# A change to a kernel

A Trainium2 kernel in raw Bass. Each change is traced through the code before it is run; then its result is given, and at the end why.

## The inputs

From the reference program:

~~~python
D_MODEL = 1024
BATCH = 1
SEQ = 512
DEPTH = 1
GRID_W = 64
HEAD_DIM = 64
ATTN_HEADS = 8
ATTN_KV_HEADS = 2
ATTN_GROUP = ATTN_HEADS // ATTN_KV_HEADS
ROPE_THETA = 10000.0
Q_BLOCK = 128
HGRN_HEADS = 8
HGRN_KEY_DIM = 64
HGRN_VAL_DIM = 64
HGRN_CHUNK = 32
ATTN_WIDTH = ATTN_HEADS * HEAD_DIM
KV_WIDTH = ATTN_KV_HEADS * HEAD_DIM
HGRN_KW = HGRN_HEADS * HGRN_KEY_DIM
HGRN_VW = HGRN_HEADS * HGRN_VAL_DIM
D_FF = 2816
NORM_EPS = 1e-6
IN_SPLITS = (ATTN_WIDTH, KV_WIDTH, KV_WIDTH, HGRN_KW, HGRN_KW, HGRN_KW, HGRN_VW, HGRN_VW, D_MODEL, D_MODEL)
IN_WIDTH = 3 * KV_WIDTH + ATTN_WIDTH - KV_WIDTH + 3 * HGRN_KW + 2 * HGRN_VW + 2 * D_MODEL
kernel_name = "hybrid_gqa_axial_hgrn2_macaron"
_drawn_inputs = setup_inputs
def setup_inputs(seed: int = 0) -> dict:
    key = jax.random.key(seed)
    ks = jax.random.split(key, 20)
    f32 = jnp.float32
    def w(k, shape, fan_in):
        return jax.random.normal(k, shape, f32) * (fan_in ** -0.5)
    def gain(k, shape):
        return 1.0 + 0.02 * jax.random.normal(k, shape, f32)
    return {
        "x": jax.random.normal(ks[0], (BATCH, SEQ, D_MODEL), f32),
        "ffn1_norm_g": gain(ks[1], (DEPTH, D_MODEL)),
        "ffn1_w_gate": w(ks[2], (DEPTH, D_MODEL, D_FF), D_MODEL),
        "ffn1_w_up": w(ks[3], (DEPTH, D_MODEL, D_FF), D_MODEL),
        "ffn1_w_down": w(ks[4], (DEPTH, D_FF, D_MODEL), D_FF),
        "mix_norm_g": gain(ks[5], (DEPTH, D_MODEL)),
        "w_in": w(ks[6], (DEPTH, D_MODEL, IN_WIDTH), D_MODEL),
        "q_norm_g": gain(ks[7], (DEPTH, HEAD_DIM)),
        "k_norm_g": gain(ks[8], (DEPTH, HEAD_DIM)),
        "hgrn_lb_logits": 0.1 * jax.random.normal(ks[9], (2, DEPTH + 1, HGRN_KW), f32),
        "hgrn_out_norm_g": gain(ks[10], (DEPTH, HGRN_VW)),
        "w_branch_attn": w(ks[11], (DEPTH, ATTN_WIDTH, D_MODEL), ATTN_WIDTH),
        "w_branch_hgrn": w(ks[12], (DEPTH, HGRN_VW, D_MODEL), HGRN_VW),
        "w_out": w(ks[13], (DEPTH, D_MODEL, D_MODEL), D_MODEL),
        "ffn2_norm_g": gain(ks[14], (DEPTH, D_MODEL)),
        "ffn2_w_gate": w(ks[15], (DEPTH, D_MODEL, D_FF), D_MODEL),
        "ffn2_w_up": w(ks[16], (DEPTH, D_MODEL, D_FF), D_MODEL),
        "ffn2_w_down": w(ks[17], (DEPTH, D_FF, D_MODEL), D_FF),
        "final_norm_g": gain(ks[18], (D_MODEL,)),
    }
def setup_inputs(seed=0):
    import zlib
    import numpy as np
    out = dict(_drawn_inputs(seed))
    spreads = {}
    factors = {'ffn1_norm_g': 5.869,
     'mix_norm_g': 5.759,
     'q_norm_g': 8.0,
     'k_norm_g': 8.0,
     'hgrn_lb_logits': 8.0,
     'hgrn_out_norm_g': 8.0,
     'ffn2_norm_g': 7.548,
     'final_norm_g': 2.91}
    for name, (base, spread) in spreads.items():
        noise = np.random.default_rng([zlib.crc32(name.encode()), seed]).standard_normal(out[name].shape)
        drawn = base * np.exp(spread * noise) if base else spread * noise
        out[name] = __import__('jax').numpy.asarray(drawn.astype(out[name].dtype))
    for name, factor in factors.items():
        out[name] = (out[name] * factor).astype(out[name].dtype)
    return out
~~~

## The kernel

This version passes the check below. Parts that the changes do not touch are left out, as marked.

~~~python
from contextlib import ExitStack
import numpy as np
import concourse.bass as bass
from concourse import mybir
F32 = mybir.dt.float32
F32R = mybir.dt.float32r
I32 = mybir.dt.int32
U32 = mybir.dt.uint32
ALU = mybir.AluOpType
ACT = mybir.ActivationFunctionType
AX = mybir.AxisListType
P = 128
D, S, FF = 1024, 512, 2816
HD = 64
NH, NKV = 8, 2
HH = 8
CHUNK = 32
SUPER = 2 * CHUNK
NSUP = S // SUPER
EPS = 1e-6
ROOT_D = D ** -0.5
KT = D // P
FT = FF // P
ST = S // P
# ... lines 25 to 27 left out
PAIRS = HH // 2
# ... lines 29 to 40 left out
V_TILES = {i: w for w, i in enumerate(i for i, (kind, _) in enumerate(PROJ) if kind in ("av", "hi"))}
# ... lines 42 to 48 left out
TILES = 2 * PAIRS
SCRATCH = 2048
ITEMS = 4 * ST
MIX_CONSTS = [("cos", S), ("sin", S), ("keep", S), ("mask", 2 * P), ("head_mean", P)]
MIX_COLS = sum(w for _, w in MIX_CONSTS)
def build(nc, xT_in, up1, down1, proj, gates, branch, wout, up2, down2, mix_const, small_const, gains, gain_row, lb_logits, x_spill, out):
    with ExitStack() as ctx:
        def sb(name, shape, dt=F32):
            return ctx.enter_context(nc.sbuf_tensor(name, shape, dt))
        def sem(name):
            return ctx.enter_context(nc.semaphore(name))
# ... lines 60 to 67 left out
        neg_max, prob_sum = sb("neg_max", [P, ITEMS, 2]), sb("prob_sum", [P, ITEMS, 2])
        inv_sum = sb("inv_sum", [P, ITEMS, 2])
        tok_sum = sb("tok_sum", [P, ST, 2])
        tok_b, tok_v, tok_y, tok_t = (sb(n, [P, ST]) for n in ("tok_b", "tok_v", "tok_y", "tok_t"))
# ... lines 72 to 77 stand in the diff
        w_hi, w_lo = sb("w_hi", [P, W_SLOTS, DW], F32R), sb("w_lo", [P, W_SLOTS, DW], F32R)
        rs = sb("rs", [P, S])
        sq_sum = sb("sq_sum", [P, S])
        sq = sb("sq", [P, S])
        REGION = 110 * 1024
        region_at = nc.sbuf_base
        sb("region", [P, REGION // 4])
        assert big_at % LINE == 0 and region_at % LINE == 0
        ffn_words = 2 * FT * S
        def at(name, kib, shape, dt=F32):
            n = 4 * int(np.prod(shape[1:]))
            assert kib * 1024 + n <= REGION, name
            return nc.alloc_sbuf_tensor_at(name, shape, dt, offset=region_at + int(kib * 1024))
        assert ffn_words * 4 <= 88 * 1024
        g_hi, g_lo = at("g_hi", 0, [P, FT, S], F32R), at("g_lo", 44, [P, FT, S], F32R)
        rs_t = at("rs_t", 94, [P, S])
        gn, sg, un = at("gn", 88, [P, S]), at("sg", 90, [P, S]), at("un", 92, [P, S])
        x_tok = at("x_tok", 94, [P, ST, D])
        out_gain = xT[:, 0:2, :].rearrange("p a b -> p (a b)")
        forget = at("forget", 0, [P, HH, S])
        yb = at("yb", 0, [P, 2 * PAIRS, S], F32R)
        ya_hi, ya_lo = at("ya_hi", 16, [P, 4, S], F32R), at("ya_lo", 24, [P, 4, S], F32R)
        hq, hgate = at("hq", 32, [P, 4, S]), at("hgate", 40, [P, 4, S])
        v_h = at("v_h", 48, [P, ST, S])
        consts = at("consts", 56, [P, MIX_COLS])
        c = {}
        col = 0
        for name, width in MIX_CONSTS:
            c[name] = consts[:, col:col + width]
            col += width
# ... lines 108 to 114 stand in the diff
        k_twice, k_low = at("k_twice", 95, [P, 2, S], F32R), at("k_low", 107, [P, S], F32R)
# ... lines 116 to 121 stand in the diff
        k_sc = [at("k_sc0", 70, [P, S]), at("k_sc1", 72, [P, S])]
        q_sc, k_end = at("q_sc", 74, [P, S]), at("k_end", 76, [P, S])
        k_nat = [at("k_nat0", 80, [P, ST, P]), at("k_nat1", 88, [P, ST, P])]
        kq_far = at("kq_far", 82, [P, NSUP, 2, CHUNK])
        state = [at("state0", 84, [P, HD, NSUP]), at("state1", 86, [P, HD, NSUP])]
        sc_m = [at("sc_m0", 96, [P, 2, S]), at("sc_m1", 100, [P, 2, S])]
        decay = [at("decay0", 104, [P, S])[:], at("decay1", 106, [P, S])[:]]
        spare = at("spare", 108, [P, 1, S])
        o_ms, o_rs = at("o_ms", 92, [P, S]), at("o_rs", 94, [P, S])
        o_t = at("o_t", 56, [P, S])
        o_u = at("o_u", 58, [P, S])
        m_hi, m_lo = at("m_hi", 66, [P, KT, S], F32R), at("m_lo", 48, [P, KT, S], F32R)
# ... lines 134 to 136 left out
        ps = ctx.enter_context(nc.psum_tensor("ps", [P, 8, S], F32))
        UP_BANKS, RES_BANKS, MEAN_BANK, Y_BANKS = (0, 2), 4, 6, (6, 7)
        XT_BANKS, TOK_BANKS = (4, 5, 7), (4, 0)
# ... lines 140 to 144 left out
        hh_done, h_done, mean_done = sem("hh_done"), sem("h_done"), sem("mean_done")
        rv_done, rln_done, ry_done, rs_done = sem("rv_done"), sem("rln_done"), sem("ry_done"), sem("rs_done")
        gate_read, up_read, sig_done = sem("gate_read"), sem("up_read"), sem("sig_done")
        prod_done, act_done, ghi_done, glo_done = sem("prod_done"), sem("act_done"), sem("ghi_done"), sem("glo_done")
        dve_seq, act_seq, pool_seq = sem("dve_seq"), sem("act_seq"), sem("pool_seq")
        lb_loaded, lb_exp, lb_ready = sem("lb_loaded"), sem("lb_exp"), sem("lb_ready")
# ... lines 151 to 157 stand in the diff
        s_done, nm_done, p_done, pt_done = sem("s_done"), sem("nm_done"), sem("p_done"), sem("pt_done")
        pta_done, ptb_done, pv_done = sem("pta_done"), sem("ptb_done"), sem("pv_done")
        inv_done, pn_done, yahi_done, yalo_done = sem("inv_done"), sem("pn_done"), sem("yahi_done"), sem("yalo_done")
# ... lines 161 to 170 left out
        ocp_done, pad_zeroed = sem("ocp_done"), sem("pad_zeroed")
# ... lines 172 to 174 left out
        spilled, x_back, sgate_done = sem("spilled"), sem("x_back"), sem("sgate_done")
# ... lines 176 to 185 left out
        head_rows = (slice(0, HD), slice(HD, P))
# ... lines 187 to 189 left out
        def _(sp):
            def x_part(n):
                sp.dma_start(xT[:, n, :], xT_in[:, n, :]).then_inc(x_loaded[n], 16)
            def weight_part(i, h):
                part = slice(PART * h, PART * (h + 1))
# ... lines 195 to 211 left out
            for name, count, width in STREAMS:
                if name == "proj":
                    for i in range(count):
                        if 8 <= i <= 12:
                            m = i - 8
                            sp.wait_ge(qn_done, m + 1)
                            if m >= 2:
                                sp.wait_ge(rope_done, m - 1)
                            for at_row in range(0, P, 32):
                                sp.dma_start(q_swap[m % 2][at_row:at_row + 32, :],
                                             qk[at_row ^ 32:(at_row ^ 32) + 32, m, :]).then_inc(qswap_done[m % 2], 16)
# ... lines 223 to 230 left out
            for t in range(ST):
                if t < ST - 1:
# ... lines 233 to 236 left out
            sp.wait_ge(out_stored, 16 * 2 * ST)
        @block.gpsimd
        def _(pool):
            nc.gpsimd.memset(g_lo[:, 0, :].bitcast(F32), 0.0).then_inc(warm_ready, 1)
            def accumulate(first, a):
# ... lines 242 to 244 left out
                else:
                    pool.wait_ge(sum_done, a)
                    nc.gpsimd.tensor_tensor(sq_sum[:], sq_sum[:], sq[:], ALU.add).then_inc(sum_done, 1)
# ... lines 248 to 251 left out
            for m in range(5):
                pool.wait_ge(qn_done, m + 1)
                if m >= 2:
                    pool.wait_ge(rope_done, m - 1)
                nc.gpsimd.tensor_tensor(q_cos[:, m % 2, :], qk[:, m, :], c["cos"], ALU.mult).then_inc(cos_done, 1)
            pool.wait_ge(s_done, 2 * ITEMS)
# ... lines 258 to 262 left out
            def to_end(u):
# ... lines 264 to 269 left out
                if u == 0:
                    pool.wait_ge(pt_done, 2 * ITEMS)
# ... lines 272 to 287 left out
                pool.wait_ge(k_done, u + 1)
                nc.gpsimd.tensor_tensor(k_end[:], k_end[:], k_in[u % 2][:], ALU.mult).then_inc(ke_done, 1)
            def gate_outputs(t):
# ... lines 291 to 298 stand in the diff
            to_end(0)
# ... lines 300 to 308 stand in the diff
                key_to_end(u + 1)
                if u and u % 2 == 0:
                    gate_outputs(u // 2 - 1)
                if u + 2 < TILES:
                    to_end(u + 2)
            gate_outputs(PAIRS - 1)
# ... lines 315 to 318 left out
            for t in range(ST):
# ... lines 320 to 322 left out
        def _(act):
# ... lines 324 to 332 left out
            def split_hi(cst, it=0, width=None):
# ... lines 334 to 339 left out
                A(w_hi[:, cst % 4, 0:width], raw[:, cst % 2, 0:width], ACT.Copy).then_inc(hi_done, 1)
            def x_tile(r, it, q, split):
# ... lines 342 to 345 left out
                A(sq[:], xT[:, n, :], ACT.Square).then_inc(sq_done, 1)
                if split:
                    A(h_hi[:, n, :], xT[:, n, :], ACT.Copy,
                      scale=gain[:, bass.ds(8 * r + n, 1)]).then_inc(hh_done, 1)
            def x_to_tokens(groups):
                for g in groups:
                    act.wait_ge(xt_done, g + 1)
                    A(x_tok[:, g // 2, S * (g % 2):S * (g % 2 + 1)], ps[:, XT_BANKS[g % 3], :], ACT.Copy).then_inc(xtok_done, 1)
            def down_tokens():
# ... lines 355 to 358 left out
                for t in range(ST):
                    act.wait_ge(res_done, t + 1)
                    A(xT[:, 2 + t, :], x_tok[:, t, 0:S], ACT.Square, scale=ROOT_D, accum_out=tok_sum[:, t, 0:1]).then_inc(tsq_done, 1)
                    for u in range(FT // 2 + 3 * t, min(FT, FT // 2 + 3 * t + 3)):
                        split_hi(base + u + AHEAD)
                for t in range(ST):
                    act.wait_ge(res_done, ST + t + 1)
                    A((xT[:, 6, :], xT[:, 7, :], sq[:], sq_sum[:])[t], x_tok[:, t, S:D], ACT.Square, scale=ROOT_D,
# ... lines 367 to 369 left out
                    act.wait_ge(tsq_done, ST + t + 1)
# ... lines 371 to 375 left out
                    A(x_tok[:, t, 0:S], x_tok[:, t, 0:S], ACT.Copy, scale=tok_y[:, t:t + 1]).then_inc(out_act, 1)
                act.wait_ge(out_act, ST)
                act.dma_start(out[ST - 1, :, 0:S], x_tok[:, ST - 1, 0:S]).then_inc(out_stored, 16)
            def rms_estimate(m):
                act.wait_ge(mean_done, m + 1)
                A(sq[:], ps[:, MEAN_BANK, :], ACT.Copy, scale=1.0 / D, bias=EPS).then_inc(rv_done, 1)
# ... lines 382 to 385 left out
            def ffn(k):
                base, f0 = BASE[f"up{k}"], FT * (k - 1)
                def up_body(it, first=False, groups=()):
                    for q in range(2):
# ... lines 390 to 400 left out
                        A(g_hi[:, 2 * it + q, :], un[:], ACT.Copy).then_inc(ghi_done, 1)
# ... lines 402 to 426 left out
            def first_parts(h):
                part = slice(PART * h, PART * (h + 1))
                for i in range(FIRST_UNITS):
                    act.wait_ge(raw_loaded[i] if h == PARTS - 1 else part_loaded[h][i], 16)
                    A(w_hi[:, i, part], raw[:, i, part], ACT.Copy).then_inc(first_hi, 1)
            first_parts(0)
            act.wait_ge(const_loaded, 16)
            for n in range(KT):
                act.wait_ge(x_loaded[n], 16)
                A(h_hi[:, n, :], xT[:, n, :], ACT.Copy, scale=gain[:, n:n + 1]).then_inc(hh_done, 1)
                if n in PART_BEHIND:
                    first_parts(PART_BEHIND.index(n) + 1)
            for n in range(KT):
                if n >= 3:
                    act.wait_ge(sum_done, n - 1)
                A((sq, un)[n % 2][:] if n else sq_sum[:], xT[:, n, :], ACT.Square).then_inc(sq_done, 1)
                if n == 2:
                    split_hi(2)
# ... lines 445 to 453 stand in the diff
                    for copy in head_rows:
                        A(k_twice[copy, a, :], qk[rows, 0, :], ACT.Copy).then_inc(khi_done, 1)
            def query_hi(t):
                act.wait_ge(rope_done, t + 2)
                if t >= 2:
                    act.wait_ge(s_done, 8 * (t - 1))
                for a, rows in enumerate(head_rows):
                    A(q_parts[t % 2][rows, a, :], qk[rows, 1 + t, :], ACT.Copy).then_inc(qhi_done, 1)
# ... lines 462 to 467 left out
                      accum_out=prob_sum[:, q, a:a + 1]).then_inc(p_done, 1)
            def normalize_probs(q):
                act.wait_ge(inv_done, q + 1)
# ... lines 471 to 477 stand in the diff
                for j in range(HH):
                    A(forget[:, j, :], forget[:, j, :], ACT.Sigmoid).then_inc(fs_done, 1)
                    if j >= 4:
# ... lines 481 to 485 left out
            act.dma_start(x_spill, xT[:]).then_inc(spilled, 16)
            nc.scalar.preload_act_table_set("natural_log_exp_and_others")
            base = BASE["proj"]
            for i, (kind, t) in enumerate(PROJ):
# ... lines 490 to 492 left out
                if 3 <= i <= 7:
# ... lines 494 to 496 left out
                        act.wait_ge(qn_done, m)
                    A(q_ms[:], ps[:, 4, :], ACT.Copy, bias=EPS).then_inc(qeps_done, 1)
                    act.wait_ge(qeps_done, m + 1)
# ... lines 500 to 505 stand in the diff
                    query_hi(QUERY_AT.index(i))
                if 0 <= i - FIRST_ITEM - 1 < ITEMS:
# ... lines 508 to 512 left out
                if kind in ("ak", "aq"):
# ... lines 514 to 517 left out
                    A(q_sq[:], qk[:, m, :], ACT.Square).then_inc(qsq_done, 1)
                w = V_TILES.get(i - 1)
                if w is not None:
                    act.wait_ge(vt_done, w + 1)
                    vt = ps[:, 7, :].rearrange("p (a b) -> p a b", b=P)
                    A(v_a[:] if w == 0 else v_h[:, :, P * (w - 1):P * w], vt, ACT.Copy).then_inc(vn_done, 1)
# ... lines 524 to 528 left out
                if 0 <= q < ITEMS:
                    exp_scores(q)
            gate_base = BASE["gates"]
            def log_f(u):
# ... lines 533 to 535 left out
                else:
                    act.wait_ge(s_done, 2 * ITEMS)
                act.wait_ge(fs_done, u + 1)
                A(k_in[u % 2][:], forget[:, u, :], ACT.Identity, bias=one_minus_lb[:, u:u + 1],
                  scale=lb_minus_one[:, u:u + 1]).then_inc(k_done, 1)
                A(forget[:, u, :], forget[:, u, :], ACT.Ln, bias=lb[:, u:u + 1], scale=one_minus_lb[:, u:u + 1]).then_inc(lf_done, 1)
# ... lines 542 to 548 stand in the diff
                b, first, end = b_cum[u % 2], (1, 0)[u % 2], (SUPER - 1, 0)[u % 2]
                A(q_sc[:], k_sc[u % 2][:], ACT.Exp).then_inc(e1_done, 1)
                act.wait_ge(fd_done, u + 1)
# ... lines 552 to 558 left out
                n = slice(first, first + NSUP - 1)
                ends = b[:].rearrange("p (n c) -> p n c", c=SUPER)[:, n, end]
                A(decay[u % 2].rearrange("p (e n) -> p e n", n=NSUP)[:, :, n],
                  ends.unsqueeze(1).to_broadcast([P, HD, NSUP - 1]), ACT.Exp).then_inc(e5_done, 1)
                act.wait_ge(e5_done, u + 1)
                A(b[:], b[:], ACT.Exp).then_inc(e4_done, 1)
            def norm_exp(t):
                act.wait_ge(oms_done, t + 1)
                A(o_ms[:], ps[:, 6, :], ACT.Copy, bias=EPS).then_inc(oeps_done, 1)
# ... lines 568 to 572 left out
                A(o_u[:], o_rs[:], ACT.Square).then_inc(oy_done, 1)
            def yb_hi(t):
                act.wait_ge(on_done, t + 1)
                A(yb[:, 2 * t, :], o_u[:], ACT.Copy).then_inc(ybhi_done, 1)
            def keys_to_sbuf(u):
# ... lines 578 to 582 left out
                for b, tokens in enumerate(head_rows):
                    A(k_nat[b][tokens, :, :].rearrange("p j c -> p (j c)"), ps[tokens, 6, :], ACT.Copy).then_inc(kn_done, 1)
            def outputs_to_sbuf(t):
# ... lines 586 to 588 left out
                for a, rows in enumerate(head_rows):
                    out = o_t[rows, :].rearrange("p (j b c) -> p j b c", b=2, c=P)
                    for b, from_rows in enumerate(head_rows):
                        A(out[:, :, b, :], ps[from_rows, 7, 2 * P * a:2 * P * (a + 1)].rearrange("p (j c) -> p j c", c=P),
                          ACT.Copy).then_inc(ocp_done, 1)
                act.wait_ge(ocp_done, 4 * t + 4)
                A(o_ms[:], o_t[:], ACT.Square).then_inc(osq_done, 1)
# ... lines 596 to 629 left out
            for n in range(KT):
# ... lines 631 to 636 left out
                A(m_hi[:, n, :], gate_at[2 * n], ACT.Copy).then_inc(mhi_done, 1)
                if n == 4:
                    act.wait_ge(mlo_done, 4)
                    act.wait_ge(spilled, 16)
# ... lines 641 to 652 left out
        def _(dve):
            V = nc.vector
            seq = [0]
            def link(ins):
                seq[0] += 1
                ins.then_inc(dve_seq, 1)
                dve.wait_ge(dve_seq, seq[0])
            def tt(out, a, b, op):
                return V.tensor_tensor(out, a, b, op)
            def stt(out, a, s, b, op0, op1):
                return V.scalar_tensor_tensor(out, a, s, b, op0, op1)
# ... lines 664 to 671 left out
            def newton(y, v, tmp):
                link(tt(tmp, y, y, ALU.mult))
                link(stt(tmp, tmp, -0.5, v, ALU.mult, ALU.mult))
                return stt(y, tmp, 1.5, y, ALU.add, ALU.mult)
            def rms_factor(m):
# ... lines 677 to 679 left out
                stt(rs[:], rs_t[:], 1.5, rs[:], ALU.add, ALU.mult).then_inc(rs_done, 1)
# ... lines 681 to 686 left out
            def residual(r, it, q, done, factor):
                n = 2 * it + q
                dve.wait_ge(unit_done, done)
                stt(xT[:, n, :], ps[:, RES_BANKS + q % 2, :], factor, xT[:, n, :], ALU.mult, ALU.add).then_inc(x_done, 1)
            def token_residual(t, half):
                out = x_tok[:, t, S * half:S * (half + 1)]
                stt(out, ps[:, TOK_BANKS[half] + t, :], 0.5, out, ALU.mult, ALU.add).then_inc(res_done, 1)
            def down_tokens():
# ... lines 695 to 697 left out
                dve.wait_ge(xtok_done, 2 * ST)
# ... lines 699 to 704 left out
                dve.wait_ge(tsq_done, ST)
                V.tensor_scalar(tok_b[:], tok_sum[:, :, 0], EPS, None, ALU.add).then_inc(tv_done, 1)
                dve.wait_ge(tv_done, 1)
                def finish(t):
                    dve.wait_ge(trs_done, t + 1)
                    stt(x_tok[:, t, S:D], x_tok[:, t, S:D], tok_y[:, t:t + 1], out_gain[:, S:D], ALU.mult, ALU.mult).then_inc(out_dve, 1)
                for t in range(ST):
# ... lines 712 to 716 left out
                    dve.wait_ge(tsq_done, ST + t + 1)
# ... lines 718 to 720 left out
                    stt(tok_y[:, col], tok_t[:, col], 1.5, tok_y[:, col], ALU.add, ALU.mult).then_inc(trs_done, 1)
                finish(ST - 1)
            def ffn(k):
                base, f0 = BASE[f"up{k}"], FT * (k - 1)
                def up_body(it, first=False):
                    for q in range(2):
# ... lines 727 to 733 left out
                        tt(gn[:], ps[:, UP_BANKS[0] + q, :], rs[:], ALU.mult).then_inc(gate_read, 1)
# ... lines 735 to 737 left out
                        tt(un[:], ps[:, UP_BANKS[1] + q, :], rs[:], ALU.mult).then_inc(up_read, 1)
                        dve.wait_ge(up_read, f + 1 + BANK_CREDIT)
                        tt(un[:], un[:], gn[:], ALU.mult).then_inc(prod_done, 1)
                        dve.wait_ge(prod_done, f + 1)
                        dve.wait_ge(sig_done, f + 1)
                        tt(un[:], un[:], sg[:], ALU.mult).then_inc(act_done, 1)
                        dve.wait_ge(ghi_done, f + 1)
                        tt(g_lo[:, 2 * it + q, :], un[:], g_hi[:, 2 * it + q, :].bitcast(F32), ALU.subtract).then_inc(glo_done, 1)
# ... lines 746 to 766 left out
            def first_parts(h):
                part = slice(PART * h, PART * (h + 1))
                for i in range(FIRST_UNITS):
                    dve.wait_ge(first_hi, FIRST_UNITS * h + i + 1)
                    tt(w_lo[:, i, part], raw[:, i, part], w_hi[:, i, part].bitcast(F32), ALU.subtract).then_inc(first_lo, 1)
            def first_sum(n):
                dve.wait_ge(sq_done, n + 1)
                dve.wait_ge(sum_done, n)
                tt(sq_sum[:], sq_sum[:], (sq, un)[n % 2][:], ALU.add).then_inc(sum_done, 1)
# ... lines 776 to 787 left out
            def y_lo(t):
                dve.wait_ge(yahi_done, t + 1)
                tt(ya_lo[:, t, :], ps[:, Y_BANKS[t % 2], :], ya_hi[:, t, :].bitcast(F32), ALU.subtract).then_inc(yalo_done, 1)
            def keys_low():
                dve.wait_ge(khi_done, 4)
                for a, rows in enumerate(head_rows):
                    tt(k_low[rows, :], qk[rows, 0, :], k_twice[rows, a, :].bitcast(F32), ALU.subtract).then_inc(klo_done, 1)
            def query_low(t):
                dve.wait_ge(qhi_done, 2 * t + 2)
                for a, rows in enumerate(head_rows):
                    tt(q_parts[t % 2][head_rows[1 - a], a, :], qk[rows, 1 + t, :], q_parts[t % 2][rows, a, :].bitcast(F32),
                       ALU.subtract).then_inc(qlo_done, 1)
            def inverse_sums(q):
                dve.wait_ge(p_done, 2 * q + 2)
                V.reciprocal(inv_sum[:, q, :], prob_sum[:, q, :]).then_inc(inv_done, 1)
# ... lines 803 to 809 stand in the diff
                        V.reduce_max(neg_max[:, q, a:a + 1], ps[:, 2 + a, :], AX.X, negate=True).then_inc(nm_done, 1)
            def lower_bound():
                dve.wait_ge(lb_loaded, 16)
                link(tt(lb[:], lbl[:, 0, :], lbl[:, 1, :], ALU.max))
                tt(lbt[:, 0, :], lbl[:, 0, :], lb[:], ALU.subtract)
                tt(lbt[:, 1, :], lbl[:, 1, :], lb[:], ALU.subtract).then_inc(lb_ready, 1)
                V.tensor_scalar(gq8[:], gain[:, 32:33], HD ** -0.5, None, ALU.mult)
                dve.wait_ge(lb_exp, 1)
                link(tt(lb[:], lbt[:, 0, :], lbt[:, 1, :], ALU.add))
                link(V.reciprocal(lb[:], lb[:]))
                link(tt(lb[:], lb[:], lbt[:, 0, :], ALU.mult))
                link(V.tensor_scalar(one_minus_lb[:], lb[:], -1.0, 1.0, ALU.mult, ALU.add))
                link(V.tensor_scalar(lb_minus_one[:], lb[:], -1.0, None, ALU.add))
            def silu(j):
                dve.wait_ge(sl_done, j + 1)
                if j < 4:
                    tt(hq[:, j, :], hq[:, j, :], silu_tmp[j][:], ALU.mult).then_inc(sil_done, 1)
                else:
                    stt(hgate[:, j - 4, :], hgate[:, j - 4, :], gain[:, 30 + j:31 + j], silu_tmp[j - 4][:],
                        ALU.mult, ALU.mult).then_inc(sil_done, 1)
            base = BASE["proj"]
            for i, (kind, t) in enumerate(PROJ):
                if i == 2:
# ... lines 833 to 840 stand in the diff
                if 0 <= i - FIRST_ITEM - 1 < ITEMS:
                    inverse_sums(i - FIRST_ITEM - 1)
                if i != 1:
# ... lines 844 to 852 left out
                dst = {"av": v_tmp[:], "hi": v_tmp[:], "ak": qk[:, 0, :], "aq": qk[:, min(1 + t, 4), :], "hf": forget[:, t, :],
                       "hq": hq[:, t % 4, :], "hg": hgate[:, t % 4, :]}[kind]
                dve.wait_ge(unit_done, base + i + 1 + W_CREDIT)
                tt(dst, ps[:, i % 2, :], rs[:], ALU.mult).then_inc(proj_read, 1)
                if 4 <= i <= 8:
# ... lines 858 to 866 stand in the diff
                    query_low(0)
                attention_step(i - FIRST_ITEM)
                if i in LOW_AT:
# ... lines 870 to 873 left out
            def gate_evac(g):
                if g == 0:
                    dve.wait_ge(spilled, 16)
                dve.wait_ge(unit_done, gate_base + g + 1 + W_CREDIT)
                tt(gate_at[g], ps[:, g % 2, :], rs[:], ALU.mult).then_inc(proj_read, 1)
            chunks = lambda t: t.rearrange("p (n c) -> p n c", c=CHUNK)
            supers = lambda t: t.rearrange("p (n c) -> p n c", c=SUPER)
            def cumulate(u):
                b, turn = b_cum[u % 2], slice(None, None, -1 if u % 2 else 1)
                dve.wait_ge(lf_done, u + 1)
                V.tensor_tensor_scan(b[:, turn], c["keep"], forget[:, u, turn], 0.0, ALU.mult, ALU.add).then_inc(b_done, 1)
# ... lines 885 to 887 left out
                tt(chunks(k_sc[u % 2][:]), b3, mid.unsqueeze(2).to_broadcast([P, 2 * NSUP, CHUNK]), ALU.subtract).then_inc(d1_done, 1)
            def normalize(t):
                dve.wait_ge(oy_done, t + 1)
                link(stt(o_u[:], o_u[:], -0.5, o_ms[:], ALU.mult, ALU.mult))
                link(stt(o_rs[:], o_u[:], 1.5, o_rs[:], ALU.add, ALU.mult))
                dve.wait_ge(og_done, t + 1)
                tt(o_u[:], o_t[:], o_rs[:], ALU.mult).then_inc(on_done, 1)
                dve.wait_ge(on_done, t + 1)
            def yb_lo(t):
                dve.wait_ge(ybhi_done, t + 1)
                tt(yb[:, 2 * t + 1, :], o_u[:], yb[:, 2 * t, :].bitcast(F32), ALU.subtract).then_inc(yblo_done, 1)
                dve.wait_ge(yblo_done, t + 1)
            def query_key(u):
# ... lines 901 to 903 left out
                tt(k_sc[par][:], k_sc[par][:], k_in[par][:], ALU.mult).then_inc(ks_done, 1)
                dve.wait_ge(ks_done, u + 1)
                dve.wait_ge(fac_done, u + 1)
                tt(kq_far[:, :, par, :], supers(k_sc[par][:])[:, :, CHUNK * par:CHUNK * (par + 1)],
# ... lines 908 to 915 stand in the diff
                    tt(q_pad[u % 2][rows, a, :], b_cum[u % 2][rows, :], hq[rows, u // 2, :], ALU.mult).then_inc(qe_done, 1)
            def mask_scores(u):
                dve.wait_ge(sc_done, u + 1)
# ... lines 919 to 921 left out
                V.copy_predicated(sc_m[d][:].rearrange("p a (j b) -> p (a j) b", b=P),
                                  c["mask"][:, P * d:P * (d + 1)].bitcast(U32).unsqueeze(1).to_broadcast([P, 2 * ST, P]),
                                  ps[:, 2:4, :].rearrange("p a (j b) -> p (a j) b", b=P)).then_inc(scm_done, 1)
            def scan_states(u):
# ... lines 926 to 929 left out
                turn = slice(None, None, -1 if u % 2 else 1)
                con, flat = ps[:, 4 + u % 2, :], state[u % 2][:].rearrange("p e n -> p (e n)")
                V.tensor_tensor_scan(flat[:, turn], decay[u % 2][:, turn], con[:, turn], 0.0, ALU.mult, ALU.add).then_inc(state_done, 1)
            g0, g1 = GATES_ATTN
            dve.wait_ge(s_done, 2 * ITEMS)
# ... lines 935 to 975 left out
            normalize(PAIRS - 1)
            yb_lo(PAIRS - 1)
# ... lines 978 to 980 left out
            for n in range(KT):
# ... lines 982 to 986 left out
                tt(gb, ps[:, bank + 1, :], gb, ALU.mult).then_inc(br_read, 1)
                dve.wait_ge(br_read, n + 1 + BANK_CREDIT)
                tt(ga, ga, gb, ALU.add).then_inc(m_done, 1)
                dve.wait_ge(mhi_done, n + 1)
                tt(m_lo[:, n, :], ga, m_hi[:, n, :].bitcast(F32), ALU.subtract).then_inc(mlo_done, 1)
# ... lines 992 to 1002 left out
        def _(pe):
            T = nc.tensor
            def product(bank, slot, tiles, moving_hi, moving_lo, first_wait=None, start=True, stop=True, off=0):
                for j in range(tiles):
# ... lines 1007 to 1011 left out
                    ins = T.matmul(ps[:, bank, :], w_lo[:, slot, cols], moving_hi(j), start=False,
# ... lines 1013 to 1018 left out
            def mean(m):
# ... lines 1020 to 1022 left out
                T.matmul(ps[:, MEAN_BANK, :], ones, sq_sum[:], start=True, stop=True).then_inc(mean_done, 1)
            def x_transposes(g):
                t, half = g // 2, g % 2
                if g >= 3:
                    pe.wait_ge(xtok_done, g - 2)
                for i in range(4):
                    ins = T.transpose(ps[:, XT_BANKS[g % 3], P * i:P * (i + 1)], xT[:, 4 * half + i, P * t:P * (t + 1)], ident)
                ins.then_inc(xt_done, 1)
            def token_products(t, half, slot, kp, last=False):
                rows = slice(P * t, P * (t + 1))
                for i in range(2):
# ... lines 1034 to 1038 left out
                    ins = T.matmul(ps[:, bank, :], g_hi[:, j, rows], w_lo[:, slot, cols], start=False, stop=end)
                return ins
            def down_tokens():
                base, half_units = BASE["down2"], FT // 2
                pe.wait_ge(xtok_done, 2 * ST)
                for half in range(2):
# ... lines 1045 to 1047 left out
                    for kp in range(half_units - (2 if half else 0)):
# ... lines 1049 to 1052 left out
                        for t in range(ST):
                            ins = token_products(t, half, cst % 4, kp)
                        ins.then_inc(unit_done, 1)
# ... lines 1056 to 1060 left out
            def first_pair():
                banks = UP_BANKS
                for j in range(KT):
# ... lines 1064 to 1071 left out
                    for i, bank in enumerate(banks):
                        T.matmul(ps[:, bank, :], w_hi[:, i, cols], h_lo[:, j, :], start=False, stop=False)
                    for i, bank in enumerate(banks):
                        if new:
                            pe.wait_ge(first_lo, FIRST_UNITS * h + i + 1)
                        ins = T.matmul(ps[:, bank, :], w_lo[:, i, cols], h_hi[:, j, :], start=False, stop=j == KT - 1)
                        if j == KT - 1:
                            ins.then_inc(unit_done, 1)
# ... lines 1080 to 1118 left out
            for _ in range(WARM):
                T.matmul(ps[:, WARM_BANK, :], g_lo[:, 0, 0:P], g_lo[:, 0, :], start=True, stop=True)
            ffn(1)
            base = BASE["proj"]
            def scores(q):
                t, qt = q // 4, q % 4
                if q == 0:
                    pe.wait_ge(klo_done, 2)
                if qt == 0:
                    pe.wait_ge(qlo_done, 2 * t + 2)
                cols = slice(P * qt, P * (qt + 1))
                for a in range(2):
                    if q:
                        pe.wait_ge(p_done, 2 * q - 1 + a)
                    T.matmul(ps[:, 2 + a, :], q_parts[t % 2][:, a, cols], k_twice[:, a, :], start=True, stop=False)
# ... lines 1134 to 1165 stand in the diff
                    scores(q)
            for i, (kind, t) in enumerate(PROJ):
                cst = base + i
# ... lines 1169 to 1176 left out
                if w is not None:
# ... lines 1178 to 1180 left out
                    for j in range(ST):
                        ins = T.transpose(ps[:, 7, P * j:P * (j + 1)], v_tmp[:, P * j:P * (j + 1)], ident)
                    ins.then_inc(vt_done, 1)
                if 2 <= i <= 6:
# ... lines 1185 to 1188 left out
                    T.matmul(ps[:, 4, :], c["head_mean"], q_sq[:], start=True, stop=True).then_inc(qms_done, 1)
# ... lines 1190 to 1204 left out
            for q, g in zip(range(len(PROJ) - FIRST_ITEM, ITEMS + 3), GATES_ATTN):
# ... lines 1206 to 1209 left out
            def mean_square(t):
                pe.wait_ge(osq_done, t + 1)
                pe.wait_ge(kn_done, 2 * min(2 * t + 3, TILES))
                T.matmul(ps[:, 6, :], c["head_mean"], o_ms[:], start=True, stop=True).then_inc(oms_done, 1)
            def key_transposes(u):
# ... lines 1215 to 1219 left out
                for j in range(ST):
                    ins = T.transpose(ps[:, 6, P * j:P * (j + 1)], k_end[:, P * j:P * (j + 1)], ident)
                ins.then_inc(kt_done, 1)
            def chunk_scores(u):
# ... lines 1224 to 1227 left out
                for j in range(ST):
# ... lines 1229 to 1234 left out
                for n in range(NSUP):
                    s0 = SUPER * (n % 2) + CHUNK * early
                    cols = slice(SUPER * n + CHUNK * late, SUPER * n + CHUNK * (late + 1))
                    for a, rows in enumerate(head_rows):
                        ins = T.matmul(ps[s0:s0 + CHUNK, 2 + a, cols], kq_far[rows, n, early, :], kq_far[rows, n, late, :],
                                       start=True, stop=True)
                ins.then_inc(sc_done, 1)
            def contributions(u):
# ... lines 1243 to 1247 left out
                for n in range(NSUP):
                    j = n // 2
                    for a, rows in enumerate(head_rows):
                        h = u // 2 * 2 + a
                        ins = T.matmul(ps[rows, 4 + u % 2, :].rearrange("p (e n) -> p e n", n=NSUP)[:, :, n],
                                       k_nat[n % 2][:, j, HD * a:HD * (a + 1)], v_h[:, j, HD * h:HD * (h + 1)], start=True, stop=True)
                ins.then_inc(con_done, 1)
            def outputs(u):
# ... lines 1256 to 1261 left out
                for j0 in (0, 2):
# ... lines 1263 to 1267 left out
                    for i in range(2):
                        for b, rows in enumerate(head_rows):
# ... lines 1270 to 1273 left out
                            ins = T.matmul(out, state[d][:, :, n + 1 if d else n - 1], q_pad[d][:, :, SUPER * n:SUPER * (n + 1)],
                                           start=False, stop=d == 1 and n >= NSUP - 3)
                ins.then_inc(o_done, 1)
# ... lines 1277 to 1316 left out
def kernel(**inputs):
# ... lines 1318 to 1335 left out
    at, start = {}, 0
    for name, width in (("aq", NH * HD), ("ak", P), ("av", P), ("hq", S), ("ff", S), ("fb", S), ("hi", S), ("hg", S),
                        ("ga", D), ("gb", D)):
        at[name] = start
# ... lines 1340 to 1368 left out
    sin = np.sin(ang).astype(np.float32)[:, p % 32].T * np.where(p % HD < 32, -1.0, 1.0)[:, None]
# ... lines 1370 to 1374 left out
    xT = a["x"][0].reshape(S, KT, P).transpose(2, 1, 0)
# ... lines 1376 to 1388 left out
~~~

## The check

Each version is built for the chip and then run in the instruction-level simulator with its race detector on. The run must end, and the outputs must be finite and agree with the reference within bounds. A version can fail by a data race, a semaphore race, a deadlock, NaN or inf, wrong values, a read of memory that it has not written, or a refusal by the build. The simulator fills memory that was never written with NaN and refuses most reads of bytes that still belong to an earlier tile.

## Change 1, to the kernel above

~~~diff
--- before.py
+++ after.py
@@ -72,6 +72,7 @@
         pad_at = -(-nc.sbuf_base // 32) * 32
         big_at = -(-(pad_at + 32) // LINE) * LINE
         sb("to_line", [P, (big_at - pad_at) // 4])
+        assert nc.sbuf_base == big_at
         xT = sb("xT", [P, KT, S])
         h_hi, h_lo = sb("h_hi", [P, KT, S], F32R), sb("h_lo", [P, KT, S], F32R)
         raw = sb("raw", [P, RAW_SLOTS, DW])
@@ -108,7 +109,9 @@
         qk = at("qk", 64, [P, 5, S])
         v_a = at("v_a", 74, [P, ST, P])
         prob = at("prob", 76, [P, 2, S])
-        prob_t = at("prob_t", 80, [P, 2, ST, P])
+        prob_t0 = nc.alloc_sbuf_tensor_at("prob_t0", [P, ST, 4, P], F32, offset=big_at + 2 * 4 * S)
+        prob_t1 = [nc.alloc_sbuf_tensor_at("prob_t1a", [P, ST // 2, 4, P], F32, offset=big_at + 6 * 4 * S),
+                   at("prob_t1b", 56, [P, ST // 2, 4, P])]
         q_cos = prob
         q_swap = [at("q_swap0", 16, [P, S]), at("q_swap1", 18, [P, S])]
         v_tmp = at("v_tmp", 85, [P, S])
@@ -116,6 +119,7 @@
         q_parts = [at("q_parts0", 99, [P, 2, S], F32R), at("q_parts1", 103, [P, 2, S], F32R)]
         q_sq, q_ms, q_rs, q_t = (at(n, 87 + 2 * i, [P, S]) for i, n in enumerate(("q_sq", "q_ms", "q_rs", "q_t")))
         silu_tmp = [q_sq, q_ms, q_rs, q_t]
+        q_t = [q_t, at("q_t1", 82, [P, S])]
         k_in = [at("k_in0", 64, [P, S]), sq_sum]
         b_cum = [at("b_cum0", 66, [P, S]), at("b_cum1", 68, [P, S])]
         q_pad = [at("q_pad0", 78, [P, 7, S])[:, 0:7:6, :], xT[:, 6:8, :]]
@@ -151,7 +155,7 @@
         proj_read = sem("proj_read")
         vt_done, vn_done = sem("vt_done"), sem("vn_done")
         qsq_done, qms_done, qeps_done, qr_done = sem("qsq_done"), sem("qms_done"), sem("qeps_done"), sem("qr_done")
-        cos_done = sem("cos_done")
+        cos_done, qy_done = sem("cos_done"), sem("qy_done")
         khi_done, klo_done, qhi_done, qlo_done = sem("khi_done"), sem("klo_done"), sem("qhi_done"), sem("qlo_done")
         qn_done, rope_done = sem("qn_done"), sem("rope_done")
         qswap_done = [sem(f"qswap_done{i}") for i in range(2)]
@@ -291,8 +295,6 @@
                 pool.wait_ge(osq_done, t + 1)
                 pool.wait_ge(sil_done, HH)
                 nc.gpsimd.tensor_tensor(o_t[:], o_t[:], hgate[:, t, :], ALU.mult).then_inc(og_done, 1)
-            pool.wait_ge(spilled, 16)
-            nc.gpsimd.memset(q_pad[1], 0.0).then_inc(pad_zeroed, 1)
             pool.wait_ge(sil_done, HH)
             pool.wait_ge(pt_done, 2 * ITEMS)
             nc.gpsimd.memset(q_pad[0], 0.0).then_inc(pad_zeroed, 1)
@@ -300,9 +302,11 @@
             query(0)
             key_to_end(0)
             pool.wait_ge(sil_done, HH)
-            pool.wait_ge(pv_done, ITEMS)
+            pool.wait_ge(pv_done, PAIRS)
             for masked in k_nat:
                 nc.gpsimd.memset(masked[:], 0.0).then_inc(zero_done, 1)
+            pool.wait_ge(spilled, 16)
+            nc.gpsimd.memset(q_pad[1], 0.0).then_inc(pad_zeroed, 1)
             to_end(1)
             for u in range(TILES - 1):
                 query(u + 1)
@@ -445,9 +449,9 @@
             ffn(1)
             def prob_t_copy(q):
                 act.wait_ge(pt_done, 2 * q + 1)
-                if q:
-                    act.wait_ge(pv_done, q)
-                A(prob_t[:, 0, :, :].rearrange("p a b -> p (a b)"), ps[:, 4, :], ACT.Copy).then_inc(pta_done, 1)
+                if q >= 4 and q % 4 == 0:
+                    act.wait_ge(pv_done, q // 4)
+                A(prob_t0[:, :, q % 4, :], ps[:, 4, :].rearrange("p (j c) -> p j c", c=P), ACT.Copy).then_inc(pta_done, 1)
             def keys_twice():
                 act.wait_ge(rope_done, 1)
                 for a, rows in enumerate(head_rows):
@@ -471,7 +475,7 @@
                 for a in range(2):
                     A(prob[:, a, :], prob[:, a, :], ACT.Copy, scale=inv_sum[:, q, a:a + 1]).then_inc(pn_done, 1)
             def y_hi(t):
-                act.wait_ge(pv_done, 4 * t + 4)
+                act.wait_ge(pv_done, t + 1)
                 A(ya_hi[:, t, :], ps[:, Y_BANKS[t % 2], :], ACT.Copy).then_inc(yahi_done, 1)
             def sigmoids():
                 act.wait_ge(proj_read, len(PROJ) + BANK_CREDIT)
@@ -500,6 +504,10 @@
                     A(q_rs[:], q_ms[:], ACT.Ln).then_inc(act_seq, 1)
                     act.wait_ge(act_seq, m + 1)
                     A(q_rs[:], q_rs[:], ACT.Exp, scale=-0.5).then_inc(qr_done, 1)
+                    act.wait_ge(qr_done, m + 1)
+                    if m >= 2:
+                        act.wait_ge(rope_done, m - 1)
+                    A(q_t[m % 2][:], q_rs[:], ACT.Square).then_inc(qy_done, 1)
                 if i == 5:
                     keys_twice()
                 if i in QUERY_AT:
@@ -542,7 +550,7 @@
             def exponentials(u):
                 act.wait_ge(d1_done, u + 1)
                 if u == 0:
-                    act.wait_ge(pv_done, ITEMS)
+                    act.wait_ge(pv_done, PAIRS)
                     act.wait_ge(zero_done, 4)
                 if u:
                     act.wait_ge(sc_done, u)
@@ -803,7 +811,9 @@
             def attention_step(q):
                 if 0 <= q - 1 < ITEMS:
                     dve.wait_ge(pt_done, 2 * q)
-                    V.tensor_copy(prob_t[:, 1, :, :].rearrange("p a b -> p (a b)"), ps[:, 5, :]).then_inc(ptb_done, 1)
+                    for half in range(2):
+                        V.tensor_copy(prob_t1[half][:, :, (q - 1) % 4, :],
+                                      ps[:, 5, S // 2 * half:S // 2 * (half + 1)].rearrange("p (j c) -> p j c", c=P)).then_inc(ptb_done, 1)
                 if 0 <= q < ITEMS:
                     for a in range(2):
                         dve.wait_ge(s_done, 2 * q + 1 + a)
@@ -833,8 +843,9 @@
                     lower_bound()
                 if 3 <= i <= 7:
                     m = i - 3
-                    dve.wait_ge(qr_done, m + 1)
-                    link(newton(q_rs[:], q_ms[:], q_t[:]))
+                    dve.wait_ge(qy_done, m + 1)
+                    link(stt(q_t[m % 2][:], q_t[m % 2][:], -0.5, q_ms[:], ALU.mult, ALU.mult))
+                    link(stt(q_rs[:], q_t[m % 2][:], 1.5, q_rs[:], ALU.add, ALU.mult))
                     stt(qk[:, m, :], qk[:, m, :], gain[:, 33:34] if m == 0 else gq8[:], q_rs[:],
                         ALU.mult, ALU.mult).then_inc(qn_done, 1)
                     dve.wait_ge(qn_done, m + 1)
@@ -858,9 +869,9 @@
                     m = i - 4
                     dve.wait_ge(mix_loaded, 16)
                     dve.wait_ge(qswap_done[m % 2], 64 * (m // 2 + 1))
-                    link(tt(q_t[:], q_swap[m % 2][:], c["sin"], ALU.mult))
+                    link(tt(q_t[m % 2][:], q_swap[m % 2][:], c["sin"], ALU.mult))
                     dve.wait_ge(cos_done, m + 1)
-                    tt(qk[:, m, :], q_cos[:, m % 2, :], q_t[:], ALU.add).then_inc(rope_done, 1)
+                    tt(qk[:, m, :], q_cos[:, m % 2, :], q_t[m % 2][:], ALU.add).then_inc(rope_done, 1)
                     dve.wait_ge(rope_done, m + 1)
                 if i == 8:
                     keys_low()
@@ -908,8 +919,8 @@
                    fac[:, par, :, par].unsqueeze(2).to_broadcast([P, NSUP, CHUNK]), ALU.mult).then_inc(kfar_done, 1)
             def query_from_edge(u):
                 dve.wait_ge(e4_done, u + 1)
-                if u == 0:
-                    dve.wait_ge(pad_zeroed, 2)
+                if u < 2:
+                    dve.wait_ge(pad_zeroed, u + 1)
                 if u >= 2:
                     dve.wait_ge(o_done, u - 1)
                 for a, rows in enumerate(head_rows):
@@ -1134,32 +1145,33 @@
                 for a, rows in enumerate(head_rows):
                     T.matmul(ps[:, 2 + a, :], q_parts[t % 2][rows, a, cols], k_low[rows, :], start=False, stop=True).then_inc(s_done, 1)
             def prob_transposes(q):
-                for a, ev in ((0, pta_done), (1, ptb_done)):
+                for a in range(2):
                     pe.wait_ge(pn_done, 2 * q + 1 + a)
-                    if q:
-                        pe.wait_ge(ev, q)
+                    if q and a == 0:
+                        pe.wait_ge(pta_done, q)
+                    if q and a == 1:
+                        pe.wait_ge(ptb_done, 2 * q)
                     for j in range(ST):
                         ins = T.transpose(ps[:, 4 + a, P * j:P * (j + 1)], prob[:, a, P * j:P * (j + 1)], ident)
                     ins.then_inc(pt_done, 1)
-            def weighted(q):
-                t, qt = q // 4, q % 4
-                if q == 0:
+            def weighted(t):
+                if t == 0:
                     pe.wait_ge(vn_done, 1)
-                if q == 4:
+                if t == 1:
                     pe.wait_ge(vn_done, 5)
-                if t >= 2 and qt == 0:
+                if t >= 2:
                     pe.wait_ge(yalo_done, t - 1)
-                pe.wait_ge(pta_done, q + 1)
-                pe.wait_ge(ptb_done, q + 1)
+                pe.wait_ge(pta_done, 4 * t + 4)
+                pe.wait_ge(ptb_done, 8 * t + 8)
                 for j in range(ST):
-                    for a in range(2):
-                        rows = slice(HD * a, HD * (a + 1))
-                        ins = T.matmul(ps[rows, Y_BANKS[t % 2], P * qt:P * (qt + 1)], v_a[:, j, rows], prob_t[:, a, j, :],
+                    for a, rows in enumerate(head_rows):
+                        probs = prob_t1[j // 2][:, j % 2, :, :] if a else prob_t0[:, j, :, :]
+                        ins = T.matmul(ps[rows, Y_BANKS[t % 2], :], v_a[:, j, rows], probs.rearrange("p s c -> p (s c)"),
                                        start=j == 0, stop=j == ST - 1)
                 ins.then_inc(pv_done, 1)
             def items(q):
-                if 0 <= q - 2 < ITEMS:
-                    weighted(q - 2)
+                if 0 <= q - 2 < ITEMS and q % 4 == 1:
+                    weighted((q - 2) // 4)
                 if 0 <= q - 1 < ITEMS:
                     prob_transposes(q - 1)
                 if 0 <= q < ITEMS:
~~~

### Trace

1. Hunks in diff order.
- Assert `nc.sbuf_base == big_at`, just before `xT`.
- `prob_t` at 80 is replaced by `prob_t0` at `big_at + 4096`, `prob_t1a` at `big_at + 12288` and `prob_t1b` at region 56.
- `q_t` becomes two buffers, the second at 82.
- New semaphore `qy_done`.
- Pool: `memset(q_pad[1])` moves behind the `k_nat` memsets, and `pv_done` is waited at `PAIRS`.
- ACT: `prob_t_copy` writes slot `q % 4`. `y_hi` and `exponentials` use the new `pv_done` counts, and a Square makes the Newton square.
- DVE: two half copies per item, a shorter Newton step, rope on `q_t[m % 2]`, and `pad_zeroed` waited at `u + 1`.
- PE: `ptb_done` is counted by 2, and `weighted` runs once per four items, 512 columns wide, in banks 6 and 7.

2. Addresses. `xT` is 8 tiles of 2048 bytes from `big_at`. `prob_t0` is 4*4*128*4 = 8192 bytes, which is `xT[:, 2:6, :]`. `prob_t1a` is 2*4*128*4 = 4096 bytes, which is `xT[:, 6:8, :]`, also `q_pad[1]`. `prob_t1b` is 4096 bytes at 56 to 60 KiB, which is `cos` (56–58) and `sin` (58–60). `keep` starts at 60, so the later scans keep their operand, and `v_h` ends at 56. `to_line` runs from `pad_at` to `big_at`, so the assert agrees with the printed arithmetic.

3. Are `cos` and `sin` still needed when `prob_t1b` is first written? The last rope is m = 4 at i = 8. DVE links the `sin` product, waits `cos_done` 5 and then `rope_done` 5. Item 0 cannot be scored before `qlo_done` 2, which follows `query_low(0)` on the same DVE stream behind the ropes. `attention_step(1)` needs `pt_done` 2, later still. Closed. `o_t` and `o_u` at 56 and 58 are used after the PE has passed `weighted(3)`.

4. Newton. ACT writes y*y to `q_t[m % 2]`, then DVE forms `-0.5*y*y*v` and `(t + 1.5)*y`, as `newton` did. At m = 2, ACT waits `rope_done` 1, the last reader of `q_t[0]`. At m = 4 it waits 3. ACT waits `qr_done` before reading `q_rs`, and DVE waits `qy_done`. `silu_tmp` was bound to the old `q_t` before the rebinding. `q_t1` (82–84) lies clear of `prob` (76–80) and `v_tmp` (85). It takes old `g_lo` bytes, but the first write follows `qms_done` from a PE already past ffn 1. Closed.

5. Shapes. ACT writes `[P, 4, 128]` from bank 4. DVE writes `[P, 2, 128]` from columns 0–255 and 256–511 of bank 5, so half h holds j = 2h and 2h+1, as `prob_t1[j // 2][:, j % 2]` reads. The moving operand is 512 contiguous fp32 and the output is one 2 KiB bank. The groups for a = 0 and a = 1 sit on rows 0–63 and 64–127. The Trainium skill's PSUM page clears bits by bank and quadrant, so the two starts do not disturb each other.

6. Counts. `weighted` runs at q = 5, 9, 13, 17 for t = 0, 1, 2, 3. For t = 0 it wants `pta_done` 4 and `ptb_done` 8, from items 0–3, whose transposes ran by `items(4)`. For t = 3 it wants 16 and 32, from transposes issued by `items(16)`. Total `pv_done` is 4 = `PAIRS`. `y_hi(t)` previously became ready at `items(4t + 5)` and still does. No cycle appears.

7. Slot reuse. ACT at item 4 waits `pv_done` 1. DVE writes item 4 into slot 0 after only `pt_done` 10; is `weighted(0)` finished? `items(5)` issues `weighted(0)` before `prob_transposes(4)`, and PE matmuls complete in program order, as the TensorE page of the Trainium skill states. The wait covers the reads. Items 8 and 12 are alike.

8. Bank 5 is refilled by transposes of item q after `ptb_done` 2q, both halves of item q-1. Bank 4 waits `pta_done` q. Bank 7 at t = 1 waits `vn_done` 5, and t = 2, 3 wait `yalo_done` 1, 2. Closed.

9. Pool. `q_pad[0]` now gives `pad_zeroed` 1 and `q_pad[1]` gives 2. `query_from_edge(0)` waits 1 and `query_from_edge(1)` waits 2, matching. The `q_pad[1]` memset follows `pv_done` 4, so `prob_t1a` has been read, and it still waits `spilled`. `to_end(0)`, `query(0)` and `key_to_end(0)` precede it and do not use that pad.

10. Who else holds `xT[:, 2:8, :]` when `prob_t0` and `prob_t1a` are first written? `act.dma_start(x_spill, xT[:]).then_inc(spilled, 16)` reads all eight tiles, and it is issued just before the projection loop. The first overwrite on ACT is `prob_t_copy(0)`:
`act.wait_ge(pt_done, 2 * q + 1)`, then with q = 0 no `pv_done` wait, then the write. Value waited: `pt_done` 1. On DVE, `attention_step(1)` waits `pt_done` 2 and writes `prob_t1a`. Neither waits `spilled`.

11. Could a chain carry `spilled`? `pt_done` 1 comes from PE after `pn_done`, from ACT after `inv_done`, from DVE after `p_done`, from ACT after `s_done` and `nm_done`. The printed links carry only compute increments. The printed waits on `spilled` are Pool's, which comes after `pv_done` 4; DVE's in `gate_evac` at `g == 0`, after the projection loop; and ACT's at `n == 4` in the merge. All follow the first overwrite. Being issued from ACT's own queue does not help: the DMA page of the Trainium skill makes the full completion increment the ordering available, and the DMA engines read while ACT proceeds. Several projections of elapsed time are not an order either.

12. Some lines of the ACT and DVE loops are left out, so an older wait there cannot be excluded. The old code had no visible need of one: its probabilities lived at 80 KiB, and its own first users of `xT` bytes, `gate_evac(0)` and the Pool memset, each carry an explicit wait. The diff adds none before the new first users.

13. Gate tiles: `gate_at` is left out. A gate result is read only after `unit_done` of its own PE product, so gates issued after `weighted(3)` are ordered behind its reads; placement of the one earlier gate cannot be checked.

14. Weighing: counts, shapes, Newton and pad order close. The spill DMA's read of `xT` tiles 2–7 against the first `prob_t0` and `prob_t1a` writes has no ordering in the printed lines. Values would probably be right by timing, but the race detector should report the pair. The forecast is a data race, first at `prob_t_copy(0)` on ACT or the matching DVE copy.

Verdict before the run: it fails with a data race (chance of passing: 30 in 100).

### Result

The version failed with a data race.

~~~text
RaceCondition: Single-core race (core 0)
WRITE(prob_t0_67) without proper synchronization with prior op READ(xT) that updates spilled to 16, but this WRITE only waited on spilled >= 0. The prior op is SDMA packets on HWDGE queue of Activation (qActDynamicHW) engines 0,1,2,3,4,5,6,7,8,9,10,11,12,13,14,15 (#6 on engine 0).
Prior Instruction I-895 : ACT DMACopy wait:S[h_done]>=16 out=[dt.float32@x_spill_dram_set:[[4096, 128], [1, 4096]]] in=[dt.float32@xT_set:[[4096, 128], [1, 4096]]] queue=qActDynamicHW mode=Copy oob_is_err=True cce_op=AluOpType.bypass single_packet=False ant_dge_precooked=True  update:S[spilled]+=16
Current Instruction I-1028 : ACT Activation wait:S[pt_done]>=1 out=[dt.float32@prob_t0_67_set:[[2048, 128], [512, 4], [1, 128]]] in=[dt.float32@ps_set+2048:[[4096, 128], [1, 512]], 0, 1, 0] func=ActivationFunctionType.Copy  update:S[pta_done]++1
~~~

## Trying a fix

Step 10 found this: prior I-895 is the `x_spill` DMA reading `xT` and raising `spilled` to 16; current I-1028 is `prob_t_copy(0)`, waiting only `pt_done` 1, hence `spilled >= 0`. The DVE copy into `prob_t1a` needs the same wait on its own engine.

~~~diff
--- before.py
+++ after.py
@@ -450,4 +450,6 @@
             def prob_t_copy(q):
                 act.wait_ge(pt_done, 2 * q + 1)
+                if q == 0:
+                    act.wait_ge(spilled, 16)
                 if q >= 4 and q % 4 == 0:
                     act.wait_ge(pv_done, q // 4)
@@ -812,4 +814,6 @@
                 if 0 <= q - 1 < ITEMS:
                     dve.wait_ge(pt_done, 2 * q)
+                    if q == 1:
+                        dve.wait_ge(spilled, 16)
                     for half in range(2):
                         V.tensor_copy(prob_t1[half][:, :, (q - 1) % 4, :],
~~~

Both first writers of the `xT` bytes now wait for the full 16 of a DMA issued before the projection loop, so the reads are ordered and no cycle can form. No tile or increment is added. The remaining risk is a hidden overlap: an early gate result placed by the left-out `gate_at` in tiles that `weighted(3)` still reads. That leaves a pass likely, not certain. Chance of passing: 84 in 100.

The patched version passed the check.

The run confirms that the two added waits suffice in the simulator; the patched version was not run on a chip. They cure the fault at its first writers and keep the whole change. Given up is the freedom of the first `prob_t0` and `prob_t1a` copies to run before the spill completes. The DVE wait was not tested alone. The forecast's gate overlap rested on the left-out `gate_at`; none was reported. No other printed place needs the wait.

## Why change 1 failed

The deciding rule builds on the DMA page of the Trainium skill, where the completion semaphore is the ordering a kernel author has: a compute engine's write over bytes that a DMA reads has to be ordered behind that DMA's completion, here by a wait for the full completion increment, and issuing the DMA from that engine's own queue does not replace it. Before the change `prob_t` lay at 80 in the region, outside `xT`, so these copies needed no such wait.

On a chip an early write could put probabilities into `x_spill`, so the hazard is real. The intervening projections make a hit unlikely; not run.

The trace in hindsight. Steps 10 and 11 decided it, and they hold: the run reported the ACT pair. It did not name the DVE pair, for which the patched version adds a wait by the same reasoning.

Steps 3, 9 and 13 rested partly on left-out lines: the calls that first use `o_t` and `o_u`, the working lines of Pool's `to_end` and `query` helpers, and `gate_at`. Step 12 openly left room for an unseen wait; the message closes that for the ACT write. In the simulator the pass of the patched version also bears out the counts, slot reuse and pad order of steps 4 to 9, and it showed no fault behind the gate doubt of step 13.

To carry over. When a buffer moves onto bytes that an outgoing DMA reads, check that the first new writer on each compute engine is ordered behind that DMA's full completion count, by its own wait or through a chain of waits. The waits of the older, later writers do not protect it.
